# A change to a kernel

A Trainium2 kernel in raw Bass. Each change is traced through the code before it is run; then its result is given, and at the end why.

## The inputs

From the reference program:

~~~python
D_MODEL = 1024
BATCH = 1
SEQ = 512
DEPTH = 2
DEC_BATCH = 8
DEC_SEQ = 8
PAST_LEN = 1024
PAGE_SIZE = 128
LRU_WIDTH = 256
LRU_BLOCKS = 4
LRU_BW = LRU_WIDTH // LRU_BLOCKS
CONV_WIDTH = 4
LRU_C = 8.0
MLA_HEADS = 8
Q_RANK = 256
KV_RANK = 128
QK_NOPE = 64
QK_ROPE = 32
V_HEAD = 64
ROPE_THETA = 10000.0
Q_BLOCK = 128
GLA_HEADS = 4
GLA_DK = 32
GLA_DV = 64
GLA_GATE_RANK = 16
GLA_TAU = 16.0
GLA_CHUNK = 16
MLA_WIDTH = MLA_HEADS * V_HEAD
GLA_WIDTH = GLA_HEADS * GLA_DV
MIX_WIDTH = LRU_WIDTH + MLA_WIDTH + GLA_WIDTH
IN_SIZES = (LRU_WIDTH, LRU_WIDTH, Q_RANK, KV_RANK, QK_ROPE,
            GLA_HEADS * GLA_DK, GLA_HEADS * GLA_DK, GLA_WIDTH, GLA_GATE_RANK, GLA_WIDTH)
IN_COLS = sum(IN_SIZES)
N_GROUPS = 4
EXPERTS_PER_GROUP = 8
N_EXPERTS = N_GROUPS * EXPERTS_PER_GROUP
TOP_K = 2
D_EXPERT = 256
EPS = 1e-6
kernel_name = 'hymba_rglru_mla_gla_hmoe_step'
F32 = jnp.float32
~~~

The reference program's inputs, by name, type and shape:

~~~text
x_prompt: float32 [1, 512, 1024]
x_sample: float32 [8, 8, 1024]
cache_ckv: float32 [2, 80, 128, 128]
cache_kpe: float32 [2, 80, 128, 32]
page_table: int32 [8, 8]
state_conv: float32 [2, 8, 3, 256]
state_lru: float32 [2, 8, 256]
state_gla: float32 [2, 8, 4, 32, 64]
norm1_g: float32 [2, 1024]
w_in: float32 [2, 1024, 1712]
conv_w: float32 [2, 4, 256]
conv_b: float32 [2, 256]
lru_wa: float32 [2, 4, 64, 64]
lru_ba: float32 [2, 256]
lru_wi: float32 [2, 4, 64, 64]
lru_bi: float32 [2, 256]
lru_lambda: float32 [2, 256]
q_norm_g: float32 [2, 256]
w_uq: float32 [2, 256, 768]
kv_norm_g: float32 [2, 128]
w_uk: float32 [2, 128, 8, 64]
w_uv: float32 [2, 128, 8, 64]
gla_wa2: float32 [2, 16, 128]
gla_ba: float32 [2, 128]
gla_norm_g: float32 [2, 64]
out_norm_g: float32 [2, 1024]
w_out: float32 [2, 1024, 1024]
norm2_g: float32 [2, 1024]
router_wg: float32 [2, 1024, 4]
router_bg: float32 [2, 4]
router_we: float32 [2, 1024, 32]
router_be: float32 [2, 32]
w_gate: float32 [2, 32, 1024, 256]
w_up: float32 [2, 32, 1024, 256]
w_down: float32 [2, 32, 256, 1024]
final_norm_g: float32 [1024]
~~~

## The kernel

This version passes the check below. Parts that the changes do not touch are left out, as marked.

~~~python
from contextlib import ExitStack
import numpy as np
import concourse.bass as bass
from concourse import mybir
F32 = mybir.dt.float32
BF16 = mybir.dt.bfloat16
I32 = mybir.dt.int32
U32 = mybir.dt.uint32
ALU = mybir.AluOpType
ACT = mybir.ActivationFunctionType
AX_X = mybir.AxisListType.X
P = 128
DEPTH, D, SEQ, NB, NQ = 2, 1024, 512, 8, 8
NS = NB * NQ
T = SEQ + NS
TT = 5
KT = D // P
HALF = T // 2
PAGE, NPAGE = 128, 8
HEADS, NOPE, ROPE, VH = 8, 64, 32, 64
GH, GDK, GDV, CH = 4, 32, 64, 16
NCH = SEQ // CH
EXPERTS, GROUPS, EPG, DE = 32, 4, 8, 256
# ... lines 24 to 35 left out
_o = np.cumsum([0, 256, 256, 256, 128, 32, 128, 128, 256, 16, 256])
# ... lines 37 to 39 left out
Z_ORDER = [4, 5, 6, 7, 0, 1, 2, 3, 8, 9, 10, 11, 12, 13]
ATT_STEPS = HEADS * 4 + 4
STATE_STEPS = (0, 1, 2, 4, 6)
INTER_STEP = STATE_STEPS[-1] + 1
# ... lines 44 to 49 stand in the diff
def rows_of(t):
    return P if t < TT - 1 else NS
C_ID, C_TRI, C_ONE, C_BLK, C_BM = 0, 128, 256, 384, 512
C_EVEN, C_ODD, C_IOTA, C_CM, C_QM, C_TOK, C_RST = 768, 1344, 1920, 2048, 2064, 2068, 2078
C_HALF = 2078 + T
C_SEL = C_HALF + 1
C_END = C_SEL + P
M_CAUSAL, M_SAMPLE, M_ID = 0, 128, 384
M_END = 512
V_CW, V_CB, V_BA, V_BI, V_LAM, V_QN, V_KN, V_GB, V_GN, V_ON, V_SC, V_SL = (
    0, 8, 10, 12, 14, 16, 18, 19, 20, 21, 29, 77)
V_END = 93
def constants():
    c = np.zeros((P, C_END), np.float32)
    i = np.arange(P)
    c[:, C_ID:C_ID + P] = np.eye(P)
    c[:, C_TRI:C_TRI + P] = i[:, None] < i[None, :]
    c[:, C_ONE:C_ONE + P] = 1.0
    c[:, C_BLK:C_BLK + P] = (i[:, None] // GDV) == (i[None, :] // GDV)
    for j in range(2):
        head = 2 * j + i // GDV
        c[:, C_BM + j * P:C_BM + (j + 1) * P] = (i[:, None] // GDK == head[None, :]) * GDK ** -0.5
    pos = np.concatenate([np.arange(SEQ), np.tile(PAGE * NPAGE + np.arange(NQ), NB)]).astype(np.float32)
    half = ROPE // 2
    inv = (np.float32(10000.0) ** (-np.arange(half, dtype=np.float32) / half)).astype(np.float32)
    ang = pos[None, :] * inv[i % half][:, None]
    sign = np.where(i % ROPE < half, -1.0, 1.0)[:, None]
    co, si = np.cos(ang), np.sin(ang) * sign
    c[:, C_EVEN:C_EVEN + T] = np.concatenate([np.ones((NOPE, T)), co[0:ROPE], si[0:ROPE]])
    c[:, C_ODD:C_ODD + T] = np.concatenate([si[0:ROPE], co[0:ROPE], np.ones((NOPE, T))])
    c[:, C_SEL:C_SEL + P] = i[:, None] % ROPE == i[None, :] % ROPE
    c[:, C_IOTA:C_IOTA + P] = i[None, :]
    c[:, C_CM:C_CM + 8] = i[:, None] // CH == np.arange(8)[None, :]
    c[:, C_CM + 8:C_CM + 16] = i[:, None] // NQ == np.arange(8)[None, :]
    c[:, C_QM:C_QM + GH] = (i[:, None] // GDK == np.arange(GH)[None, :]) * GDK ** -0.5
    for k in range(2):
        c[:, C_TOK + k:C_TOK + 2 * TT:2] = i[:, None] + P * np.arange(TT)[None, :] + k * T - EMPTY
    c[:, C_HALF] = 2 * EMPTY + i // SLOTS
# ... lines 88 to 90 left out
    m = np.zeros((P, M_END), np.float32)
    m[:, M_CAUSAL:M_CAUSAL + P] = np.where(i[None, :] <= i[:, None], 0.0, NEG)
    b2, q = i // 64, i % NQ
    for p in range(4):
        kb, kk = np.arange(NS) // NQ, np.arange(NS) % NQ
        ok = (kb[None, :] == (2 * p + b2)[:, None]) & (kk[None, :] <= q[:, None])
        m[:, M_SAMPLE + p * NS:M_SAMPLE + (p + 1) * NS] = np.where(ok, 0.0, NEG)
    m[:, M_ID:M_ID + P] = np.eye(P)
# ... lines 99 to 115 left out
def psum_plan():
    keys = [("hn", t, g) for t in range(3) for g in range(2)]
    for m, h in z_steps():
# ... lines 119 to 123 left out
        if m == Z_X + 1:
            keys += [("qsum", 0), ("qsum", 1), ("kvsum", 0), ("kvsum", 1), ("kr", 0), ("kr", 1)]
            keys += [("gate", 0, k) for k in range(3)]
        if m == Z_Y + 1:
            keys += [("q", hd, h) for hd in range(HEADS) for h in range(2)]
            keys += [("gate", 1, k) for k in range(3)]
            keys += [("alpha", h) for h in range(2)]
            keys += [("kn", p) for p in range(4)]
        if m == Z_GV + 1:
            keys += [("vtok", n) for n in range(3)]
    keys += [("ktok", n) for n in range(2)]
    for s in range(ATT_STEPS):
        keys += list(attention_order(s))
        if s < 4:
            keys += [("v", s)]
        if s == 1:
            keys += [("qa", 0), ("qa", 1), ("ctok",), ("qp", 0), ("qp", 1)]
        if s in STATE_STEPS:
            keys += [("delta", STATE_STEPS.index(s))]
        if s == INTER_STEP:
            keys += [("inter", g) for g in range(3)]
        for p, at in enumerate(SAMPLE_AT):
            if s == at:
                keys += [("ss", p, k) for k in range(3)]
            if s == at + 3:
                keys += [("sp", p, k) for k in range(3)] + [("sv", p)]
            if s == at + 6:
                keys += [("svt", p)]
        if s in DP_STEPS:
            d = DP_STEPS.index(s)
            keys += [("dp", d, 0), ("dp", d, 1)]
            if d < NQ:
                keys += [("ds", d)]
        if s == GN_STEP:
            keys += [("gnorm", j, h) for j in range(2) for h in range(2)]
        if s == EARLY_STEP + 1:
# ... lines 160 to 169 stand in the diff
    place = {k: (n % 8, n // 8) for n, k in enumerate(plan)}
    assert len(place) == len(plan)
    uses = [sum(1 for b, _ in place.values() if b == k) for k in range(8)]
    with ExitStack() as ctx:
        def sb(name, shape, dt=F32):
            return ctx.enter_context(nc.sbuf_tensor(name, shape, dt))
        def sem(name):
            return ctx.enter_context(nc.semaphore(name))
        cst = sb("cst", [P, C_END])
        mask = sb("mask", [P, M_END], BF16)
        x = sb("x", [P, TT, D])
        vec = sb("vec", [P, V_END])
        sm = sb("sm", [P, 268])
        wlru = sb("wlru", [P, 4 * P])
        wa2 = sb("wa2", [P, P])
        wrt = sb("wrt", [P, KT * 36])
        rbias = sb("rbias", [P, 36])
        ra = sb("ra", [P, 4608])
        rb = sb("rb", [P, 4096])
        re = sb("re", [P, 15616])
        rf = sb("rf", [P, 5280])
        rg = sb("rg", [P, 12288])
        pages = sb("pages", [1, NB * NPAGE], I32)
        blocks = sb("blocks", [1, 128], I32)
        slots = sb("slots", [P, TABLE], U32)
        slot_now = [sb(f"slot_now{k}", [P, 1], U32) for k in range(2)]
        homes = sb("homes", [P, TABLE], U32)
        home_now = [sb(f"home_now{k}", [P, 1], U32) for k in range(2)]
        bank = [ctx.enter_context(nc.psum_tensor(f"bank{b}", [P, 512], F32)) for b in range(8)]
        ident, tri, ones, blk64 = (cst[:, k:k + P] for k in (C_ID, C_TRI, C_ONE, C_BLK))
        turn_by = [cst[:, k:k + T] for k in (C_EVEN, C_ODD)]
        sel = cst[:, C_SEL:C_SEL + P]
        iota = cst[:, C_IOTA:C_IOTA + P]
        idb = mask[:, M_ID:M_ID + P]
        def cut(region, at, *dims):
            n = int(np.prod(dims))
            v = region[:, at:at + n]
            if len(dims) == 1:
                return v
            names = "abcd"[:len(dims)]
            return v.rearrange(f"p ({' '.join(names)}) -> p {' '.join(names)}",
                               **{k: d for k, d in zip(names, dims)})
        hT = cut(ra, 0, KT, T)
        vt = cut(ra, 0, 4, HEADS * VH)
        pT = [cut(ra, 2048, 10, P), cut(ra, 3328, 10, P), cut(rf, 3900, 10, P)]
        xg = [cut(ra, 0, 512), cut(rf, 4096, 512)]
        ysb = [cut(rb, 512, 512), cut(rf, 4608, 512)]
        rows_now = wlru[:, :]
        win = cut(rb, 0, 4, KT, P)
        wout = [cut(rg, 0, KT, 512), cut(ra, 0, KT, 512)]
        xT = cut(rb, 0, 4, 2, SLOTS)
        act1 = cut(rb, 1024, P)
        act2 = cut(rb, 1280, P)
        actT = cut(rb, 1536, 2, SLOTS)
        warm = cut(rb, 1800, 1)
# ... lines 225 to 247 left out
        xs = cut(re, 12416, 2, D)
# ... lines 249 to 291 left out
        S = {n: sem(n) for n in names}
# ... lines 293 to 295 left out
        wout_in = [sem(f"wout{k}_in") for k in range(2)]
# ... lines 297 to 301 left out
        def begin(pe, L, key):
            b, n = place[key]
            if L * uses[b] + n > 0:
                pe.wait_ge(read[b], L * uses[b] + n)
            return bank[b]
        def done(ins, key):
            ins.then_inc(full[place[key][0]], 1)
        def take(eng, L, key):
            b, n = place[key]
            eng.wait_ge(full[b], L * uses[b] + n + 1)
            return bank[b]
        def give(ins, key):
            ins.then_inc(read[place[key][0]], 1)
        def after(eng, L, key):
            b, n = place[key]
            eng.wait_ge(read[b], L * uses[b] + n + 1)
        def steps(eng, name):
            count = [0]
            def link(ins):
                count[0] += 1
                ins.then_inc(S[name], 1)
                eng.wait_ge(S[name], count[0])
            return link
        halves = [slice(0, HALF), slice(HALF, T)]
        gaT = cut(re, 14592, T)
        eps_col = sm[:, 210:211]
        sums, rsums, peaks = (sm[:, k:k + 16] for k in (220, 236, 252))
        merged = [outA[:, 0, :], outA[:, 1, :]] + [outB[:, k, :] for k in range(4)] + [outC[:, 0, :], outC[:, 1, :]]
        x_in = [sem(f"x{t}_in") for t in range(TT)]
        rows_out = [sem(f"rows_out{k}") for k in range(2)]
# ... lines 332 to 338 stand in the diff
        r_gi, r_ei = (cut(rb, 380 + 40 * k, TT, 8).bitcast(U32) for k in range(2))
        r_gid, r_sum, r_two = (cut(rb, 460 + 5 * k, TT) for k in range(3))
        r_eid = cut(rb, 475, TT, 2)
        r_gone = cut(rb, 485, TT, GROUPS)
        r_diff = cut(rb, 505, TT, GROUPS + 1)
        r_any, r_rank, r_hi = (cut(rb, 530 + 160 * k, TT, EXPERTS) for k in range(3))
        r_h2, r_l2 = (cut(rb, 1010 + 10 * k, 2 * TT) for k in range(2))
        r_nb = cut(rb, 1062, EXPERTS)
        r_tot = cut(rb, 3800, TT, EXPERTS)
        r_tab = cut(rb, 1094, 100)
        r_pairs = cut(rb, 4000, 32)
        r_sel, r_prod = (cut(rb, 1200 + 320 * k, TT, 2, EXPERTS) for k in range(2))
        r_home, r_second = (cut(rb, 1200 + 160 * k, TABLE) for k in range(2))
        r_lo1 = cut(rb, 1840, 2 * TT, P)
        r_hi1 = cut(rb, 3120, 2 * TT, TABLE)
        def xs_free(eng, n, t):
            if n < 2 * DEPTH and n % 2 == 0 and t >= 2:
                take(eng, n // 2, ("hn", t - 2, 1))
            if n % 2 == 1 and n > 1:
# ... lines 358 to 369 stand in the diff
            even = eng.value_load(blocks[0:1, 66:67], min_val=0, max_val=DEPTH * (MAXBLK + 1))
            pairs = (eng.value_load(blocks[0:1, 65:66], min_val=EXPERTS, max_val=MAXBLK) + 1) >> 1
            return even, pairs
        def key_rows(eng, copy, L, p):
            bk, key = take(eng, L, ("kn", p)), ("kn", p)
            copy(kt[0:NOPE, 2 * p, :], bk[0:NOPE, :])
            give(copy(kt[NOPE:P, 2 * p + 1, :], bk[NOPE:P, :]), key)
        @block.sync
        def _(sp):
            for t in range(TT):
                src = a["x_prompt"][t * P:(t + 1) * P, :] if t < 4 else a["x_sample"]
                sp.dma_start(x[:rows_of(t), t, :], src).then_inc(x_in[t], 16)
                if t == 0:
                    sp.dma_start(gain, a["norm1_g"][0:1, :].to_broadcast([P, D])).then_inc(S["gain_in"], 16)
                if t == 1:
                    sp.dma_start(cst[:, :], a["cst"]).then_inc(S["const_in"], 16)
                    sp.dma_start(rf[:, 0:M_END], a["msk"]).then_inc(S["mask_in"], 16)
            sp.dma_start(pages[:, :], a["page_table"]).then_inc(S["mask_in"], 16)
            def load_gain(n, row):
                if n > 0:
                    sp.wait_ge(S["xs_ready"], TT * n)
                sp.dma_start(gain, row.to_broadcast([P, D])).then_inc(S["gain_in"], 16)
            for L in range(DEPTH):
# ... lines 393 to 395 left out
                for n, m in enumerate(Z_ORDER):
                    if n >= 4:
                        take(sp, L, ("z", Z_ORDER[n - 4], 1))
                    sp.dma_start(cut(rb, (n % 4) * 1024, 1024), a["win"][L, m]).then_inc(win_in[n % 4], 16)
                    if n == 4:
                        sp.dma_start(cut(re, 13568, 512), a["ukT"][L]).then_inc(S["uk_in"], 16)
                        sp.dma_start(uk, a["uk"][L]).then_inc(S["uk_in"], 16)
                        sp.dma_start(uv, a["w_uv"][L]).then_inc(S["uv_in"], 16)
                    if n == 3:
                        if L > 0:
                            sp.wait_ge(S["combined"], TT * L)
                        sp.dma_start(cut(re, 1152, 2048), a["wq"][L]).then_inc(S["wq_in"], 16)
# ... lines 408 to 410 left out
                        sp.dma_start(wrt[:, :], a["wrt"][L]).then_inc(S["router_in"], 16)
# ... lines 412 to 431 left out
                sp.dma_start(wout[0], wo_rows[:, :, 0:512]).then_inc(wout_in[0], 16)
                take(sp, L, ("pv", 3))
                sp.dma_start(wout[1], wo_rows[:, :, 512:1024]).then_inc(wout_in[1], 16)
# ... lines 435 to 440 left out
                def load_gate_up(e, s):
                    region, at = wgu_at[s]
                    sp.dma_start(cut(region, at, 4, 1024), expert_weights(e, slice(0, 4))).then_inc(wgu_in[s], 16)
# ... lines 444 to 463 stand in the diff
                if L + 1 < DEPTH:
                    load_gain(2 * L + 2, a["norm1_g"][L + 1:L + 2, :])
                else:
                    load_gain(2 * DEPTH, a["final_norm_g"].rearrange("(a d) -> a d", a=1))
                done_before = sp.value_load(blocks[0:1, 99:100], min_val=0, max_val=DEPTH * MAXBLK)
                def reload_slot(g, s):
# ... lines 470 to 472 left out
                    load_gate_up(g * RING + s, s)
                    load_down(g * RING + s, s)
# ... lines 475 to 483 left out
                for n in range(2 * TT):
                    t, k = n // 2, n % 2
                    r, at = rows_of(t), k * T + t * P
                    sp.dma_start(ygat[:r, n, :], y_rows[at:at + r, :]).then_inc(ygat_in[n], 16)
# ... lines 488 to 491 left out
            for t in range(TT):
                r = rows_of(t)
                sp.wait_ge(S["xs_ready"], TT * 2 * DEPTH + t + 1)
                dst = o["y_prompt"][t * P:(t + 1) * P, :] if t < 4 else o["y_sample"]
                sp.dma_start(dst, xs[:r, t % 2, :]).then_inc(y_out[t % 2], 16)
            sp.wait_ge(y_out[0], 48)
            sp.wait_ge(y_out[1], 32)
            for n in ("ckv_out", "kpe_out", "ctail_out", "lru_out"):
# ... lines 500 to 502 left out
        def _(pool):
            pool.wait_ge(S["mask_in"], 32)
            nc.gpsimd.tensor_copy(mask[:, :], rf[:, 0:M_END]).then_inc(S["mask_cast"], 1)
            pool.wait_ge(S["mask_cast"], 1)
            for L in range(DEPTH):
# ... lines 508 to 534 left out
                pool.dma_start(o["ckv"][L], ckvT).then_inc(S["ckv_out"], 16)
# ... lines 536 to 545 left out
                pool.dma_start(o["kpe"][L], kpeT[0:ROPE, :]).then_inc(S["kpe_out"], 16)
# ... lines 547 to 557 left out
                for n in range(4 * TT):
                    t, h = n // 4, n % 4
                    r, cm = rows_of(t), C_CM + (8 if t == TT - 1 else 0)
# ... lines 561 to 564 left out
                    nc.gpsimd.tensor_tensor(
                        gmsk[n % 8][:r, :].rearrange("p (c e) -> p c e", c=8),
                        vtok[:r, t, h * GDV:(h + 1) * GDV].unsqueeze(1).to_broadcast([r, 8, GDV]),
                        cst[:r, cm:cm + 8].unsqueeze(2).to_broadcast([r, 8, GDV]), ALU.mult) \
# ... lines 569 to 572 left out
                for d in range(1, CH):
# ... lines 574 to 580 left out
                        cumP[:, :, d:CH], cumP[:, :, 0:n], ALU.subtract)
                    if d < NQ:
                        n = NQ - d
                        last = nc.gpsimd.tensor_tensor(
# ... lines 585 to 593 stand in the diff
                def pause(cell):
                    nc.gpsimd.tensor_tensor(sm[0:1, cell:cell + 1], cst[0:1, 0:1], cst[0:1, 0:1], ALU.mult)
                def next_slots(k, block):
                    nc.gpsimd.tensor_copy(slot_now[k][:, :], slots[:, block]).then_inc(S["slot_copied"], 1)
# ... lines 598 to 638 left out
                    pause(217 + k)
        @block.scalar
        def _(act):
            link = steps(act, "scalar_steps")
# ... lines 643 to 653 stand in the diff
                    x_done(act, n, t)
                    link(fn(junk[:r, :], x[:r, t, :], ACT.Square, accum_out=sm[:r, t:t + 1]))
                    fn(sm[:r, 5 + t:6 + t], sm[:r, t:t + 1], ACT.Sqrt, scale=1.0 / D, bias=eps_col[:r]) \
                        .then_inc(S["ssq_ready"], 1)
# ... lines 658 to 663 stand in the diff
                    give(fn(dst, bk[:, 0:HALF], ACT.Ln, scale=1.0 / n, bias=eps_col), key)
                for key, dst, n, signal in what:
                    after(act, L, key)
                    fn(dst, dst, ACT.Exp, scale=-0.5).then_inc(S[signal], 1)
            xc, R, I, C, H = lru
            def gates(L, t):
# ... lines 670 to 674 left out
                for k, dst in ((0, R), (1, I)):
                    last = fn(dst[:, SEQ:].rearrange("p (b c) -> p b c", c=NQ + 1)[:, :, 1:],
                              bk[:, k * NS:(k + 1) * NS].rearrange("p (b q) -> p b q", q=NQ), ACT.Tanh,
# ... lines 678 to 692 left out
            for L in range(DEPTH):
                norm_sums(2 * L)
                for g in range(2):
                    half_out(L, "hn", TT - 1, g)
# ... lines 697 to 782 left out
                def squares(slots):
                    for n in slots:
                        fn(osq[:, n, :], merged[MERGE_ORDER[n]], ACT.Square).then_inc(S["osq_ready"], 1)
# ... lines 786 to 788 left out
                for s in range(ATT_STEPS):
# ... lines 790 to 815 left out
                    if s == 1:
                        for e in range(2):
                            bk = take(act, L, ("qa", e))
                            give(copy(qas[:, :, :].rearrange("p b (h e q) -> p e h b q", e=2, q=NQ)[:, e],
                                      bk[:, 0:4 * NS].rearrange("p (h b q) -> p h b q", b=NB, q=NQ)), ("qa", e))
                        bk = take(act, L, ("ctok",))
                        give(copy(ctok[:NS, :], bk[:NS, 0:P]), ("ctok",))
                        for e in range(2):
                            bk = take(act, L, ("qp", e))
                            give(copy(qp[:, :, :].rearrange("p b (h e q) -> p e h b q", e=2, q=NQ)[:, e],
                                      bk[:, 0:4 * NS].rearrange("p (h b q) -> p h b q", b=NB, q=NQ)), ("qp", e))
                    if s >= 10 and (s - 2) % 8 == 0:
# ... lines 828 to 831 left out
                        give(copy(spread, bk[:, :]), ("rs", p))
                    for p, at in enumerate(SAMPLE_AT):
                        if s == at + 1:
# ... lines 835 to 837 left out
                        if s == at + 3:
                            probabilities_out(p)
                        if s == at + 6:
# ... lines 841 to 847 left out
                        group_rstds(0, 2)
                act.wait_ge(S["out_b"], L + 1)
                for p in range(4):
                    after(act, L, ("pv", p))
# ... lines 852 to 859 stand in the diff
                def rows_transposed(n):
                    act.wait_ge(S["rows_turned"], n)
                    copy(xT, bank[0][:, :].rearrange("p (k h n) -> p k h n", k=4, h=2)).then_inc(S["xt_ready"], 1)
                done_before = act.value_load(blocks[0:1, 99:100], min_val=0, max_val=DEPTH * MAXBLK)
# ... lines 864 to 872 left out
        def _(dve):
            V = nc.vector
            link = steps(dve, "vector_steps")
            def norm_rows(n, tiles):
                dve.wait_ge(S["gain_in"], 16 * (n + 1))
# ... lines 878 to 884 stand in the diff
            link(V.memset(sm[:, :], 0.0))
            V.memset(eps_col, EPS).then_inc(S["final_ready"], 1)
            dve.wait_ge(S["final_ready"], 1)
            dve.wait_ge(S["const_in"], 16)
            for L in range(DEPTH):
                if L == 0:
                    norm_rows(0, range(TT))
# ... lines 892 to 1074 left out
                def inter_out(g):
                    bk, key = take(dve, L, ("inter", g)), ("inter", g)
                    n, at = (256, 256 * g) if g < 2 else (NS, SEQ)
                    give(V.tensor_copy(oacc[:, :, at:at + n], bk[:, 0:2 * n].rearrange("p (j n) -> p j n", j=2)), key)
                    after(dve, L, key)
                def chunked(v, n, at, k):
                    size, part = (CH, v[:, 0:SEQ]) if k == 0 else (NQ, v[:, SEQ:T])
# ... lines 1082 to 1145 left out
                def normed_groups(slots, ready):
                    dve.wait_ge(S["ors_ready"], 6 * L + ready)
                    for n in slots:
                        k, g = MERGE_ORDER[n], (0, 0, 2, 2, 1, 1, 1, 1)[n]
                        V.scalar_tensor_tensor(merged[k], merged[k], vec[:, V_ON + k:V_ON + k + 1], ors[:, g, :],
                                               ALU.mult, ALU.mult).then_inc(S["merged"], 1)
                products(0)
                for s in range(ATT_STEPS):
# ... lines 1154 to 1158 left out
                    if s > 0 and s % 8 == 0:
                        at = 8 * ((s // 8 - 1) % 2)
                        for w in range(s - 8, s):
                            after(dve, L, ("s", w // 4, w % 4))
                        V.reciprocal(rsums[:, at:at + 8], sums[:, at:at + 8]).then_inc(S["rs_ready"], 1)
# ... lines 1164 to 1168 left out
                    if s in STATE_STEPS:
                        states(STATE_STEPS.index(s))
                    if s + 1 in DP_STEPS[1:]:
                        products(DP_STEPS.index(s + 1))
# ... lines 1173 to 1176 left out
                    if s - 1 in DP_STEPS:
                        accumulate(DP_STEPS.index(s - 1))
                    for p, at in enumerate(SAMPLE_AT):
                        if s == at:
                            sample_max(p)
                        if s == at + 1:
                            sample_divide(p)
                        if s == at + 4:
# ... lines 1185 to 1189 left out
                    if s == GN_STEP + 1:
                        for j in range(2):
                            for h, cols in enumerate(halves):
# ... lines 1193 to 1197 left out
                        link(V.scalar_tensor_tensor(gout, gw, 1.0, gout, ALU.add, ALU.mult))
                        V.scalar_tensor_tensor(outC, gout, 0.5, oacc, ALU.mult, ALU.mult).then_inc(S["out_c"], 1)
                bk = take(dve, L, ("uvs",))
                give(V.tensor_copy(outB[:, :, SEQ:T], bk[:, 0:4 * NS].rearrange("p (j n) -> p j n", j=4)), ("uvs",))
# ... lines 1202 to 1219 stand in the diff
                bk = take(dve, L, ("logits",))
                V.tensor_tensor(r_log[:, 0:4, :], bk[:, 0:144].rearrange("p (t n) -> p t n", t=4),
                                rbias[:, :].unsqueeze(1).to_broadcast([P, 4, 36]), ALU.add)
                give(V.tensor_tensor(r_log[:NS, 4, :], bk[:NS, 144:180], rbias[:NS, :], ALU.add), ("logits",))
                after(dve, L, ("logits",))
# ... lines 1225 to 1234 left out
                for g in range(GROUPS):
                    part = r_log[:, :, GROUPS + EPG * g:GROUPS + EPG * (g + 1)]
                    link(V.tensor_tensor(r_part, part, r_gone[:, :, g:g + 1].to_broadcast([P, TT, EPG]), ALU.mult))
# ... lines 1238 to 1258 left out
                give(V.tensor_copy(r_tot, bk[:, 160:320].rearrange("p (t e) -> p t e", t=TT)), ("rank",))
# ... lines 1260 to 1337 left out
                for n in range(2 * TT):
                    t, k = n // 2, n % 2
                    r = rows_of(t)
# ... lines 1341 to 1346 left out
                    if k == 1:
                        dve.wait_ge(S["ygat_used"], 2 * TT * L + n + 1)
                        V.memset(sm[:, 205:206], 0.0).then_inc(S["combined"], 1)
                        if t > 0:
                            norm_rows(2 * L + 2, (t - 1,))
                norm_rows(2 * L + 2, (TT - 1,))
        @block.tensor
        def _(pe):
            mm, tr = nc.tensor.matmul, nc.tensor.transpose
            pe.wait_ge(S["const_in"], 16)
            pe.wait_ge(S["mask_cast"], 1)
# ... lines 1358 to 1364 stand in the diff
                            ins = tr(bk[:, k * P:k * P + r], normed(n, t)[:r, (4 * g + k) * P:(4 * g + k + 1) * P],
                                     ident[:r, :r])
                        done(ins, (kind, t, g))
            for L in range(DEPTH):
                transpose_rows(L, "hn", 2 * L, range(3))
                for t in range(3):
                    for g in range(2):
                        after(pe, L, ("hn", t, g))
                def gate_products(t):
# ... lines 1374 to 1376 left out
                    for k in range(2):
                        bk = begin(pe, L, ("gate", t, k))
                        done(mm(bk[:, :], wlru[:, (2 * k + t) * P:(2 * k + t + 1) * P], lru[0][:, 0:SEQ],
                                start=True, stop=True), ("gate", t, k))
                    bk = begin(pe, L, ("gate", t, 2))
                    for k in range(2):
                        ins = mm(bk[:, k * NS:(k + 1) * NS], wlru[:, (2 * k + t) * P:(2 * k + t + 1) * P], xcs,
                                 start=True, stop=True)
                    done(ins, ("gate", t, 2))
                for m, h in z_steps():
                    n = Z_ORDER.index(m)
                    if h == 1 and n == 0:
                        for t in range(3, TT):
                            for g in range(2):
                                after(pe, L, ("hn", t, g))
                    pe.wait_ge(win_in[n % 4], 16 * (L * WUSES[n % 4] + n // 4 + 1))
                    mrows, cols = 80 if m == Z_PE else P, halves[h]
                    bk = begin(pe, L, ("z", m, h))
                    for k in range(KT):
                        ins = mm(bk[:mrows, 0:HALF], win[:, n % 4, k, :mrows], hT[:, k, cols],
                                 start=k == 0, stop=k == KT - 1)
                    done(ins, ("z", m, h))
# ... lines 1399 to 1519 left out
                def sample_values(p):
                    for k in range(3):
                        after(pe, L, ("ss", p, k))
                    for k in range(3):
                        bk = begin(pe, L, ("sp", p, k))
                        if k < 2:
                            for j in range(4):
                                at = (4 * k + j) * P
# ... lines 1528 to 1581 left out
                for s in range(ATT_STEPS):
                    for key in attention_order(s):
                        kind, hd = key[0], key[1]
# ... lines 1585 to 1623 left out
                    for p, at in enumerate(SAMPLE_AT):
                        if s == at:
# ... lines 1626 to 1631 left out
                        if s == at + 3:
                            sample_values(p)
                        if s == at + 6:
                            sample_turn(p)
                    if s in DP_STEPS:
                        offset_sums(DP_STEPS.index(s))
# ... lines 1638 to 1644 left out
                bk = begin(pe, L, ("uvs",))
                for hd in range(HEADS):
                    ins = mm(bk[64 * (hd % 2):64 * (hd % 2) + 64, NS * (hd // 2):NS * (hd // 2 + 1)],
                             uv[:, hd * VH:(hd + 1) * VH], qas[:, :, NQ * hd:NQ * (hd + 1)], start=True, stop=True)
                done(ins, ("uvs",))
                def out_products(bk, n, t, slots):
                    r = rows_of(t)
                    for i in slots:
                        k = MERGE_ORDER[i]
                        if n == 0 and t == 0:
                            pe.wait_ge(S["merged"], 8 * L + i + 1)
# ... lines 1656 to 1685 stand in the diff
                for at, weights in ((0, tri), (TT * EXPERTS, ones)):
                    mm(bk[:, at:at + 128], weights, r_any[:, 0:4, :], start=True, stop=True)
                    ins = mm(bk[:, at + 128:at + 160], weights[:NS, :], r_any[:NS, 4, :], start=True, stop=True)
                done(ins, ("rank",))
                bk = begin(pe, L, ("table",))
                for n in range(2 * TT):
                    r = rows_of(n // 2)
                    pe.wait_ge(S["place_ready"], 2 * TT * L + n + 1)
                    ins = mm(bk[:, 0:TABLE], r_lo1[:r, n, :], r_hi1[:r, n, :], start=n == 0, stop=n == 2 * TT - 1)
                done(ins, ("table",))
                after(pe, L, ("table",))
                pe.wait_ge(S["route_ready"], L + 1)
                def rows_transpose(n):
                    pe.wait_ge(S["staged"], n)
                    for k in range(4):
                        ins = tr(bank[0][:, k * P:(k + 1) * P], rows_now[:, k * P:(k + 1) * P], ident)
# ... lines 1702 to 1704 left out
                def expert(g, s):
# ... lines 1706 to 1709 left out
                    with pe.Fori(0, count) as c:
                        pe.wait_ge(wgu_in[s], (g + loads) * 16)
                        pe.wait_ge(S["xt_ready"], ever + c + L + 1)
                        for k in range(KT):
                            for h in range(2):
                                ins = mm(bank[2][SLOTS * h:SLOTS * (h + 1), 0:DE], xT[:, k % 4, k // 4, :],
                                         wgu[s][:, k, h * DE:(h + 1) * DE], start=k == 0, stop=k == KT - 1)
# ... lines 1717 to 1719 left out
                        tr(bank[4][:, 0:P], act2, ident).then_inc(S["at_done"], 1)
# ... lines 1721 to 1736 left out
                for name in ("gu_done", "rows_turned", "at_done", "down_done"):
                    mm(bank[7][0:1, 0:1], ident[:, 0:1], ident[:, 0:1], start=True, stop=True).then_inc(S[name], 1)
# ... lines 1739 to 1745 left out
def lay_out(i):
    f = {k: np.asarray(v) for k, v in i.items()}
    cst, msk = constants()
# ... lines 1749 to 1751 left out
    down = f["w_down"].reshape(DEPTH, EXPERTS, 2, P, D).transpose(0, 1, 3, 2, 4).reshape(DEPTH, EXPERTS, P, 2 * D)
    d["w_moe"] = np.concatenate([gate_up, down], axis=3).reshape(DEPTH, EXPERTS, P, 6, D).transpose(0, 1, 3, 2, 4)
    d["w_uv"] = d["w_uv"].reshape(DEPTH, P, HEADS * VH)
    d["x_prompt"] = f["x_prompt"].reshape(SEQ, D)
    d["x_sample"] = f["x_sample"].reshape(NS, D)
    d["cst"], d["msk"] = cst, msk
    def cols(v):
        return np.moveaxis(v.reshape(DEPTH, -1, P), 1, 2)
    d["vecs"] = np.concatenate([
        cols(f["conv_w"]), cols(f["conv_b"]), cols(f["lru_ba"]), cols(f["lru_bi"]), cols(f["lru_lambda"]),
        cols(f["q_norm_g"]), cols(f["kv_norm_g"]), cols(f["gla_ba"]),
        cols(np.tile(f["gla_norm_g"], (1, 2))), cols(f["out_norm_g"]),
        cols(f["state_conv"].reshape(DEPTH, NB, 3, 2, P).transpose(0, 3, 1, 2, 4)),
        cols(f["state_lru"].reshape(DEPTH, NB, 2, P).transpose(0, 2, 1, 3)),
    ], axis=2)
    w = f["w_in"]
    pad = np.zeros((DEPTH, D, P - 2 * ROPE - 16), np.float32)
    kpe = w[..., K_PE:K_PE + ROPE]
    w = np.concatenate([
        w[..., X_LRU:C_Q + 256], w[..., C_KV:C_KV + P],
        kpe[..., 16:], kpe[..., :16], kpe, w[..., G_A:G_A + 16], pad,
        w[..., G_Q:G_V + 256], w[..., G_O:G_O + 256]], axis=2)
    d["win"] = w.reshape(DEPTH, KT, P, ZT, P).transpose(0, 3, 2, 1, 4).reshape(DEPTH, ZT, P, KT * P)
    q = f["w_uq"].reshape(DEPTH, 2, P, HEADS, NOPE + ROPE)
    pe = q[..., NOPE:]
    rot = np.concatenate([pe[..., 16:], pe[..., :16]], axis=-1)
    tiles = np.concatenate([q[..., :NOPE], pe, rot], axis=-1)
    tiles[:, :, :, 1::2] = np.concatenate([rot, pe, q[..., :NOPE]], axis=-1)[:, :, :, 1::2]
    d["wq"] = tiles.reshape(DEPTH, 2, P, HEADS * P).transpose(0, 2, 1, 3).reshape(DEPTH, P, 2048)
    d["uk"] = f["w_uk"].reshape(DEPTH, P, HEADS * NOPE)
    d["ukT"] = f["w_uk"].transpose(0, 2, 3, 1).reshape(DEPTH, 4, P, P).transpose(0, 2, 1, 3).reshape(DEPTH, P, 512)
    bd = np.zeros((DEPTH, P, 2, 2, P), np.float32)
    for g, name in enumerate(("lru_wa", "lru_wi")):
        for n in range(4):
            r = slice(64 * (n % 2), 64 * (n % 2) + 64)
            bd[:, r, g, n // 2, r] = f[name][:, n]
    d["wlru"] = bd.reshape(DEPTH, P, 512)
    wr = np.concatenate([f["router_wg"], f["router_we"]], axis=2)
    d["wrt"] = wr.reshape(DEPTH, KT, P, 36).transpose(0, 2, 1, 3).reshape(DEPTH, P, KT * 36)
    d["rbias"] = np.concatenate([f["router_bg"], f["router_be"]], axis=1)
    d["cache"] = np.concatenate([f["cache_ckv"], f["cache_ckv"].transpose(0, 1, 3, 2)], axis=3)
    d["cache_kpe"] = f["cache_kpe"].transpose(0, 1, 3, 2)
    d["page_table"] = f["page_table"].reshape(1, NB * NPAGE)
    d["state_gla"] = f["state_gla"].transpose(0, 2, 3, 1, 4).reshape(DEPTH, P, NB, GDV)
    return {k: np.ascontiguousarray(d[k]) for k in _INS}
def hand_back(r):
    y, ckv, kpe = r["y_prompt"].reshape(1, SEQ, D), r["ckv"].transpose(0, 2, 1), r["kpe"].transpose(0, 2, 1)
    conv = r["conv"].transpose(0, 3, 2, 1).reshape(DEPTH, 27, 256)
    lru = r["lru"].transpose(0, 3, 2, 1).reshape(DEPTH, 9, 256)
    return (
        y, r["y_sample"].reshape(NB, NQ, D),
        ckv[:, None, :SEQ], kpe[:, None, :SEQ],
        ckv[:, SEQ:].reshape(DEPTH, NB, NQ, P), kpe[:, SEQ:].reshape(DEPTH, NB, NQ, ROPE),
        conv[:, None, :3], conv[:, 3:].reshape(DEPTH, NB, 3, 256),
        lru[:, None, 0], lru[:, 1:],
        r["gla_p"].reshape(DEPTH, 1, GH, GDK, GDV),
        r["gla_s"].reshape(DEPTH, GH, GDK, NB, GDV).transpose(0, 3, 1, 2, 4),
    )
def kernel(**inputs):
# ... lines 1811 to 1814 left out
    a = {n: nc.dram_tensor(f"in_{n}", v.shape, mybir.dt.from_np(v.dtype), kind="ExternalInput").ap()
         for n, v in arrays.items()}
    o = {n: nc.dram_tensor(f"out_{n}", s, F32, kind="ExternalOutput").ap() for n, s in _OUTS.items()}
# ... lines 1818 to 1820 left out
~~~

## The check

Each version is built for the chip and then run in the instruction-level simulator with its race detector on. The run must end, and the outputs must be finite and agree with the reference within bounds. A version can fail by a data race, a semaphore race, a deadlock, NaN or inf, wrong values, a read of memory that it has not written, or a refusal by the build. The simulator fills memory that was never written with NaN and refuses most reads of bytes that still belong to an earlier tile.

## Change 1, to the kernel above

~~~diff
--- before.py
+++ after.py
@@ -44,6 +44,7 @@
 DP_STEPS = [INTER_STEP + 1 + d + d // 12 for d in range(CH)]
 SAMPLE_AT = (14, 19, 24, 29)
 EARLY_STEP = 30
+ROWS_ORDER = (4, 0, 1, 2, 3)
 MERGE_ORDER = (0, 1, 6, 7, 2, 3, 4, 5)
 NORM_GROUPS = {0: (0, 2, 256), 2: (2, 4, 256), 1: (4, 8, 512)}
 GN_STEP = DP_STEPS[-1] + 2
@@ -160,10 +161,10 @@
             keys += [("osum", g, h) for g in (0, 2) for h in range(2)]
     keys += [("uvs",)] + [("wo", 0, t) for t in range(3)]
     keys += [("osum", 1, h) for h in range(2)]
-    keys += [("wo", 0, t) for t in range(3, TT)] + [("wo", 1, t) for t in range(TT)]
-    keys += [("hm", t, g) for t in range(2) for g in range(2)] + [("logits",)]
-    keys += [("hm", t, g) for t in range(2, TT) for g in range(2)]
-    keys += [("rank",), ("table",)]
+    keys += [("wo", 0, 3), ("wos",)]
+    for n, t in enumerate(ROWS_ORDER[:4]):
+        keys += [("wo", 1, n), ("hm", t, 0), ("hm", t, 1)]
+    keys += [("lt", 0), ("hm", 3, 0), ("hm", 3, 1), ("lt", 1), ("logits",), ("rank",), ("table",)]
     return keys
 def hybrid_step(nc, a, o):
     plan = psum_plan()
@@ -332,7 +333,9 @@
         y_out = [sem(f"y_out{k}") for k in range(2)]
         ygat_in = [sem(f"ygat_in{k}") for k in range(2 * TT)]
         WUSES = [sum(1 for n in range(ZT) if n % 4 == k) for k in range(4)]
-        xs2 = [xs[:, 0, :], xs[:, 1, :], cut(rf, 0, D), cut(rf, 3510, D), cut(rf, 1206, D)]
+        xs2 = [xs[:, 0, :], xs[:, 1, :], cut(rf, 0, D), cut(rf, 3510, D), cut(re, 3072, D)]
+        hmT = [cut(re, 0, KT, 3 * P), cut(rb, 2048, KT, P + NS)]
+        lgT = cut(rb, 1200, T)
         acc = [0]
         r_log = cut(rb, 0, TT, 36)
         r_g, r_g8, r_e, r_e8, r_part = (cut(rb, 180 + 40 * k, TT, 8) for k in range(5))
@@ -358,12 +361,25 @@
                 eng.wait_ge(rows_out[t % 2], 16 * (n // 2) * (3 if t % 2 == 0 else 2))
             if n == 2 * DEPTH and t >= 2:
                 eng.wait_ge(y_out[t % 2], 16 * (t // 2))
+        def tiles(n):
+            return ROWS_ORDER if n % 2 == 1 else range(TT)
+        def turn(n, t):
+            return TT * n + (ROWS_ORDER.index(t) if n % 2 == 1 else t) + 1
+        def turned(kind, t, g):
+            r = rows_of(t)
+            if kind == "hn":
+                return hT[:, 4 * g:4 * g + 4, t * P:t * P + r]
+            at = t * P if t < 3 else (t - 3) * P
+            return hmT[t // 3][:, 4 * g:4 * g + 4, at:at + r]
         def normed(n, t):
             return xs2[t] if n % 2 == 1 else xs[:, t % 2, :]
         def x_done(eng, n, t):
             if n % 2 == 1:
-                after(eng, n // 2, ("wo", 0, t))
-                after(eng, n // 2, ("wo", 1, t))
+                if t == TT - 1:
+                    after(eng, n // 2, ("wos",))
+                else:
+                    after(eng, n // 2, ("wo", 0, t))
+                    after(eng, n // 2, ("wo", 1, t))
             elif n > 0:
                 eng.wait_ge(S["combined"], TT * (n // 2 - 1) + t + 1)
         def block_counts(eng):
@@ -444,20 +460,22 @@
                 def load_down(e, s):
                     region, at = wdn_at[s]
                     sp.dma_start(cut(region, at, 2, 1024), expert_weights(e, slice(4, 6))).then_inc(wdn_in[s], 16)
-                take(sp, L, ("wo", 0, TT - 1))
-                load_gate_up(0, 0)
-                load_down(0, 0)
-                take(sp, L, ("wo", 1, TT - 1))
-                for s in range(1, 4):
+                take(sp, L, ("wos",))
+                for s in range(2):
                     load_gate_up(s, s)
                     load_down(s, s)
+                take(sp, L, ("wo", 1, 3))
+                load_gate_up(3, 3)
+                load_down(3, 3)
+                load_gate_up(5, 5)
                 sp.wait_ge(rows_out[0], 48 * (L + 1))
+                take(sp, L, ("lt", 0))
+                load_gate_up(2, 2)
+                load_down(2, 2)
                 sp.wait_ge(rows_out[1], 32 * (L + 1))
-                take(sp, L, ("hm", TT - 1, 1))
+                take(sp, L, ("hm", 3, 1))
                 load_gate_up(4, 4)
                 load_down(4, 4)
-                take(sp, L, ("logits",))
-                load_gate_up(5, 5)
                 sp.wait_ge(S["route_ready"], L + 1)
                 take(sp, L, ("table",))
                 load_down(5, 5)
@@ -585,9 +603,9 @@
                             gdiff[:, d % 2, SEQ:SEQ + NB * n].rearrange("p (c n) -> p c n", n=n),
                             cumS[:, :, d:NQ], cumS[:, :, 0:n], ALU.subtract)
                     last.then_inc(S["diff_ready"], 1)
-                for t in range(TT):
+                for t in tiles(2 * L + 1):
                     r = rows_of(t)
-                    pool.wait_ge(S["xs_ready"], TT * (2 * L + 1) + t + 1)
+                    pool.wait_ge(S["xs_ready"], turn(2 * L + 1, t))
                     pool.dma_start(h_rows[t * P:t * P + r, :], xs2[t][:r, :]).then_inc(rows_out[t % 2], 16)
                 pool.wait_ge(rows_out[0], 48 * (L + 1))
                 pool.wait_ge(rows_out[1], 32 * (L + 1))
@@ -643,11 +661,11 @@
             copy, fn = nc.scalar.copy, nc.scalar.activation
             def half_out(L, kind, t, g=0):
                 bk, r = take(act, L, (kind, t, g)), rows_of(t)
-                give(copy(hT[:, 4 * g:4 * g + 4, t * P:t * P + r],
+                give(copy(turned(kind, t, g),
                           bk[:, :].rearrange("p (k n) -> p k n", k=4)[:, :, 0:r]), (kind, t, g))
             def norm_sums(n):
                 junk = cut(rb, 0, D) if n % 2 == 1 else cut(rg, 0, D)
-                for t in range(TT):
+                for t in tiles(n):
                     r = rows_of(t)
                     if n == 0:
                         act.wait_ge(x_in[t], 16)
@@ -658,6 +676,10 @@
                     if n % 2 == 0 and n < 2 * DEPTH and t >= 1:
                         half_out(n // 2, "hn", t - 1)
                         half_out(n // 2, "hn", t - 1, 1)
+                    if n % 2 == 1 and t < 3:
+                        half_out(n // 2, "hm", ROWS_ORDER[t])
+                    if n % 2 == 1 and t == 2:
+                        half_out(n // 2, "hm", 2)
             def rstds(L, *what):
                 for key, dst, n, signal in what:
                     bk = take(act, L, key)
@@ -852,8 +874,13 @@
                 squares(range(4, 8))
                 group_rstds(1)
                 norm_sums(2 * L + 1)
-                for t in range(TT):
-                    half_out(L, "hm", t)
+                bk = take(act, L, ("lt", 0))
+                copy(lgT[0:36, 0:3 * P], bk[0:36, 0:3 * P])
+                give(copy(lgT[64:100, 0:3 * P], bk[64:100, 0:3 * P]), ("lt", 0))
+                half_out(L, "hm", 3)
+                bk = take(act, L, ("lt", 1))
+                copy(lgT[0:36, 3 * P:T], bk[0:36, 0:P + NS])
+                give(copy(lgT[64:100, 3 * P:T], bk[64:100, 0:P + NS]), ("lt", 1))
                 act.wait_ge(S["sel_exp"], L + 1)
                 fn(r_diff, r_diff, ACT.Exp).then_inc(S["sel_exp_done"], 1)
                 act.wait_ge(S["route_ready"], L + 1)
@@ -878,7 +905,7 @@
                 for t in tiles:
                     r = rows_of(t)
                     xs_free(dve, n, t)
-                    dve.wait_ge(S["ssq_ready"], TT * n + t + 1)
+                    dve.wait_ge(S["ssq_ready"], turn(n, t))
                     link(V.reciprocal(sm[:r, 5 + t:6 + t], sm[:r, 5 + t:6 + t]))
                     V.scalar_tensor_tensor(normed(n, t)[:r, :], x[:r, t, :], sm[:r, 5 + t:6 + t], gain[:r, :],
                                            ALU.mult, ALU.mult).then_inc(S["xs_ready"], 1)
@@ -1202,18 +1229,32 @@
                 after(dve, L, ("uvs",))
                 V.tensor_copy(sm[:, 202:203], sm[:, 190:191]).then_inc(S["out_b"], 1)
                 normed_groups(range(4, 8), 6)
+                def add_rows(n, t):
+                    key = ("wo", n, t)
+                    bk, half = take(dve, L, key), x[:, t, 512 * n:512 * n + 512]
+                    give(V.tensor_tensor(half, half, bk[:, :], ALU.add), key)
+                def half_out(t):
+                    bk, r = take(dve, L, ("hm", t, 1)), rows_of(t)
+                    give(V.tensor_copy(turned("hm", t, 1), bk[:, :].rearrange("p (k n) -> p k n", k=4)[:, :, 0:r]),
+                         ("hm", t, 1))
+                for t in range(4):
+                    add_rows(0, t)
+                bk = take(dve, L, ("wos",))
                 for n in range(2):
-                    for t in range(TT):
-                        bk, r, key = take(dve, L, ("wo", n, t)), rows_of(t), ("wo", n, t)
-                        half = x[:r, t, 512 * n:512 * n + 512]
-                        give(V.tensor_tensor(half, half, bk[:r, :], ALU.add), key)
-                        if n == 1 and t > 0:
-                            norm_rows(2 * L + 1, (t - 1,))
-                norm_rows(2 * L + 1, (TT - 1,))
-                for t in range(TT):
-                    bk, r = take(dve, L, ("hm", t, 1)), rows_of(t)
-                    give(V.tensor_copy(hT[:, 4:8, t * P:t * P + r],
-                                       bk[:, :].rearrange("p (k n) -> p k n", k=4)[:, :, 0:r]), ("hm", t, 1))
+                    half = x[:NS, 4, 512 * n:512 * n + 512]
+                    ins = V.tensor_tensor(half, half, bk[NS * n:NS * (n + 1), :], ALU.add)
+                give(ins, ("wos",))
+                dve.wait_ge(S["ckv_out"], 16 * (L + 1))
+                dve.wait_ge(S["kpe_out"], 16 * (L + 1))
+                for n, t in enumerate(ROWS_ORDER[:4]):
+                    norm_rows(2 * L + 1, (t,))
+                    if n > 0:
+                        half_out(ROWS_ORDER[n - 1])
+                    if n == 3:
+                        half_out(2)
+                    add_rows(1, n)
+                norm_rows(2 * L + 1, (3,))
+                half_out(3)
                 link(V.memset(rb[:, 0:1200], 0.0))
                 link(V.memset(r_g, -3.0e38))
                 dve.wait_ge(S["router_in"], 32 * (L + 1))
@@ -1358,7 +1399,7 @@
             def transpose_rows(L, kind, n, tiles):
                 for t in tiles:
                     r = rows_of(t)
-                    pe.wait_ge(S["xs_ready"], TT * n + t + 1)
+                    pe.wait_ge(S["xs_ready"], turn(n, t))
                     for g in range(2):
                         bk = begin(pe, L, (kind, t, g))
                         for k in range(4):
@@ -1656,30 +1697,57 @@
                         ins = mm(bk[:r, :], merged[k][:, t * P:t * P + r], wout[n][:, k, :],
                                  start=i == 0, stop=i == 7)
                     return ins
+                def router_products(part):
+                    n = 3 * P if part == 0 else P + NS
+                    bk = begin(pe, L, ("lt", part))
+                    for k in range(KT):
+                        at = 64 * (k % 2)
+                        ins = mm(bk[at:at + 36, 0:n], wrt[:, 36 * k:36 * k + 36], hmT[part][:, k, :],
+                                 start=k < 2, stop=k >= KT - 2)
+                    done(ins, ("lt", part))
                 pe.wait_ge(wout_in[0], 16 * (L + 1))
                 begun = []
-                for t in range(TT):
+                for t in range(4):
                     if t == 3:
                         group_sums(1)
                     begun.append(begin(pe, L, ("wo", 0, t)))
                     out_products(begun[t], 0, t, range(0, 4))
-                for t in range(TT):
+                for t in range(4):
                     done(out_products(begun[t], 0, t, range(4, 8)), ("wo", 0, t))
                 pe.wait_ge(wout_in[1], 16 * (L + 1))
-                for t in range(TT):
-                    done(out_products(begin(pe, L, ("wo", 1, t)), 1, t, range(8)), ("wo", 1, t))
-                transpose_rows(L, "hm", 2 * L + 1, (0, 1))
+                bk = begin(pe, L, ("wos",))
+                for i, k in enumerate(MERGE_ORDER):
+                    for n in range(2):
+                        ins = mm(bk[NS * n:NS * (n + 1), :], merged[k][:, SEQ:T], wout[n][:, k, :],
+                                 start=i == 0, stop=i == 7)
+                done(ins, ("wos",))
                 pe.wait_ge(S["router_in"], 32 * (L + 1))
+                for n, t in enumerate(ROWS_ORDER[:4]):
+                    bk = begin(pe, L, ("wo", 1, n))
+                    if n == 3:
+                        out_products(bk, 1, n, range(5))
+                        transpose_rows(L, "hm", 2 * L + 1, (t,))
+                        done(out_products(bk, 1, n, range(5, 8)), ("wo", 1, n))
+                    else:
+                        done(out_products(bk, 1, n, range(8)), ("wo", 1, n))
+                        transpose_rows(L, "hm", 2 * L + 1, (t,))
+                for t in range(3):
+                    for g in range(2):
+                        after(pe, L, ("hm", t, g))
+                router_products(0)
+                transpose_rows(L, "hm", 2 * L + 1, (3,))
+                for t in (4, 3):
+                    for g in range(2):
+                        after(pe, L, ("hm", t, g))
+                router_products(1)
                 logits = begin(pe, L, ("logits",))
-                for t in range(TT):
-                    r = rows_of(t)
-                    after(pe, L, ("hm", t, 0))
-                    after(pe, L, ("hm", t, 1))
-                    for k in range(KT):
-                        ins = mm(logits[:r, 36 * t:36 * t + 36], hT[:, k, t * P:t * P + r], wrt[:, 36 * k:36 * k + 36],
-                                 start=k == 0, stop=k == KT - 1)
-                    if t + 2 < TT:
-                        transpose_rows(L, "hm", 2 * L + 1, (t + 2,))
+                for part in range(2):
+                    after(pe, L, ("lt", part))
+                    for t in range(3 * part, min(3 * part + 3, TT)):
+                        r = rows_of(t)
+                        for h in range(2):
+                            ins = mm(logits[:r, 36 * t:36 * t + 36], lgT[64 * h:64 * h + 36, t * P:t * P + r],
+                                     ident[64 * h:64 * h + 36, 64 * h:64 * h + 36], start=h == 0, stop=h == 1)
                 done(ins, ("logits",))
                 pe.wait_ge(S["sel_ready"], L + 1)
                 bk = begin(pe, L, ("rank",))
~~~

### Trace

1. The diff, hunk by hunk.
 - `ROWS_ORDER = (4, 0, 1, 2, 3)`: a new processing order for row tiles.
 - `psum_plan`: `("wos",)` replaces `wo,0,4` and `wo,1,4`; the `hm` keys interleave with `wo,1`; `lt,0` and `lt,1` are new.
 - `xs2[4]` moves to re 3072..4096; `hmT` takes re 0..3072 and rb 2048..3584; `lgT` takes rb 1200..1776.
 - Helpers `tiles`, `turn`, `turned`; `x_done` uses `wos` for tile 4.
 - SP: expert ring slots load on new conditions.
 - Pool: row stores follow the new order.
 - ACT: `half_out` into `turned`, `hm` copies inside `norm_sums`, `lt` copies into `lgT`.
 - DVE: `add_rows`, `wos` adds, waits on `ckv_out` and `kpe_out`, `norm_rows` in the new order, `half_out`.
 - PE: `router_products`, `wos` products, interleaved transposes, logits formed from `lgT` and `ident`.

2. Bank rotation. Number banks relative to `uvs` = 0. Then wo00..02 = 1..3, osum = 4,5, wo03 = 6, wos = 7, wo10 = 0, hm4 = 1,2, wo11 = 3, hm0 = 4,5, wo12 = 6, hm1 = 7,0, wo13 = 1, hm2 = 2,3, lt0 = 4, hm3 = 5,6, lt1 = 7, logits = 0, rank = 1, table = 2. PE begins in that order: `group_sums(1)` comes at t == 3 before `begin(wo,0,3)`, and wo13 is begun before the transpose of tile 2. The order matches the plan.

3. Can this rotation deadlock? wo13 needs hm(4,0) read by ACT, which happens in `norm_sums` at t = 0 after Square of tile 0; that needs wo10, already done. hm(2,0) needs hm(4,1) read by DVE, which is `half_out(4)` at n = 1. hm(2,1) needs wo11, read at n = 1. lt0 needs hm(0,0), read by ACT at t = 1. hm(3,0) needs hm(0,1), read by DVE at n = 2. lt1 needs hm(1,0), read at t = 2. No wait points forward.

4. The n = 3 knot. PE issues five products of wo13, then transposes tile 2, then finishes wo13. DVE runs `norm_rows(2)`, `half_out(1)`, `half_out(2)`, then `add_rows(1,3)`. Tile 2's sum of squares on ACT needs wo12, added by DVE at n = 2. ACT then copies hm(1,0) and hm(2,0) before waiting on wo13 for tile 3. Transpose 2 does not depend on the end of wo13, so all three engines advance.

5. Counts. `turn(1,4)` = 5+0+1 = 6, `turn(1,0)` = 7, `turn(1,3)` = 10. ACT emits `ssq_ready`, DVE emits `xs_ready` and Pool waits in that same order. `load_gain` waits for totals of five per norm and is unaffected. Rows 4, 0 and 2 give rows_out[0] 48 per layer; rows 1 and 3 give rows_out[1] 32. These agree with the waits.

6. `tiles` is also a parameter of `norm_rows` and `transpose_rows`. There `for t in tiles` uses the parameter and only `turn` is called, so the shadowing does no harm.

7. `wos`: outputs `bk[0:64]` and `bk[64:128]`, both 512 columns, K = 128. These are different column tiles in disjoint quadrants, each with its own start at i == 0. The Trainium skill's PSUM page clears written-bits per bank and quadrant, so neither start clears the other. DVE adds `x[:NS,4,...]` at partition 0 with PSUM at partition 64; only one operand is SBUF, so the rule on two SBUF inputs does not apply. The give on the second add covers the first, since the queue is in order.

8. `router_products`: even k goes to partitions 0..35, odd k to 64..99, with `start=k < 2` and stop at k >= 6. The quadrants are 0,1 against 2,3, each chain has four terms, and K is 128 for both. Sound. ACT copies exactly 36 + 36 rows into `lgT`, with columns 0..383 from part 0 and 384..575 from part 1. Every row later read is written.

9. Buffer reuse. `hmT[0]` is read by lt0; SP waits `rows_out[0]` and takes lt0 before loading slot 2. `hmT[1]` and `lgT` lie above the `memset(rb[:, 0:1200])`; `r_sel` at 1200 and `r_lo1` at 1840 are written after logits is full, hence after PE has read them. ACT's junk rb 0..1023 ends before `ssq_ready` of tile 3, which `norm_rows(3)` waits on. The slot addresses `wgu_at` and `wdn_at`, the places of `merged`, and the earlier tenants of re and rb are left out, so slots 0 and 1 after `wos` and the early tenants of `hmT` cannot be closed from print. DVE's waits on `ckv_out` and `kpe_out` precede the first write of `xs2[4]`, and through `xs_ready` the writes of `hmT`.

10. The logits products: `mm(logits[:r, 36 * t:...], lgT[64 * h:64 * h + 36, ...], ident[64 * h:64 * h + 36, 64 * h:64 * h + 36], start=h == 0, stop=h == 1)`. Values: h = 0 copies the even-k sum, h = 1 adds the odd-k sum, so arithmetic in program order is right. Shapes agree: K = 36, out r by 36.

11. Which rows of the array do they use? h = 0 has operands at partitions 0..35, h = 1 at 64..99. These are two different row tiles, issued back to back with no wait, into the same bank, the same quadrants and even the same elements. For t = 0: rows 0..35 and then 64..99 both write `logits[:128, 0:36]`. Does anything order them? Only the PE queue. The Trainium skill's PSUM page says different row tiles may not access one PSUM bank at the same time, that software must keep them apart, and that two such writes in one bank and quadrant raise `PSUM_COLLISION`, at four or more fp32 columns. Here there are 36. Its TensorE page says such tiles run concurrently, starting about 4 ns apart; completion in program order does not separate their writes.

12. Does the older code ever do this in print? The head-pair products go to separate banks: `("qa", e)` and `("qp", e)` are split by head parity, each read as `bk[:, 0:4 * NS]`, although 8 heads of 64 columns are 512 fp32 and would fit one bank. That is consistent with the rule being kept, though their products are left out. The column-tile pairs in steps 7 and 8 are the permitted kind; step 11 is not.

13. Weighing. Bank rotation, order of waits, counts and shapes close. The fault met is the pair of row tiles in the logits bank, ten matmuls per layer with no wait between them, which occurs on every schedule. What remains uncertain is whether the check reports a collision within one engine's queue; if it does not, the values come out right. The forecast is a PSUM bank conflict at the logits products.

Verdict before the run: it fails with a data race (chance of passing: 45 in 100).

### Result

The version failed with a data race.

~~~text
PsumBankConflict: PSUM bank conflict (core 0): PE WRITE(bank6) and the earlier PE WRITE(bank6) both use PSUM bank 6, partitions 0-31, and nothing orders them: the earlier instruction is PE instruction #1091 and engine PE is only synchronized with PE instructions through #1082. PSUM collision: two Tensor Engine matmuls from different row tiles (stationary operands at SBUF partitions 0 and 64, tiling mode 64x128) write the same PSUM bank quadrant (partitions 0-127 and 0-127) without ordering. The PE array runs different row tiles of one tiling mode concurrently; on trn2 this is NRT error 1004 (PSUM_COLLISION) at 4 or more fp32 columns per matmul and silently wrong sums at 1-2 columns.
Prior Instruction I-9618 :  PE Matmult wait:S[bank2_read]>=34 out=[dt.float32@bank6_set:[[512, 128], [1, 36]]] in=[dt.float32@cst_set:[[2783, 36], [1, 36]], dt.float32@rb_set+1200:[[4096, 36], [1, 128]]] start_tensor_calc=True stop_tensor_calc=False tile_size=(64, 128) tile_position=(0, 0) 
Current Instruction I-9619 :  PE Matmult out=[dt.float32@bank6_set:[[512, 128], [1, 36]]] in=[dt.float32@cst_set+178176:[[2783, 36], [1, 36]], dt.float32@rb_set+263344:[[4096, 36], [1, 128]]] start_tensor_calc=False stop_tensor_calc=True tile_size=(64, 128) tile_position=(64, 0) 
~~~

## Trying a fix

Step 11 found this: I-9618 reads `lgT` at partition 0, I-9619 at 64, and both write bank 6 unordered. A wait on the first product's completion is needed inside each pair. Alternating which half goes first leaves no row-tile switch between pairs.

~~~diff
--- before.py
+++ after.py
@@ -337,4 +337,5 @@
         hmT = [cut(re, 0, KT, 3 * P), cut(rb, 2048, KT, P + NS)]
         lgT = cut(rb, 1200, T)
+        half_logits = sem("half_logits")
         acc = [0]
         r_log = cut(rb, 0, TT, 36)
@@ -1746,7 +1747,10 @@
                     for t in range(3 * part, min(3 * part + 3, TT)):
                         r = rows_of(t)
-                        for h in range(2):
+                        for i, h in enumerate((t % 2, 1 - t % 2)):
                             ins = mm(logits[:r, 36 * t:36 * t + 36], lgT[64 * h:64 * h + 36, t * P:t * P + r],
-                                     ident[64 * h:64 * h + 36, 64 * h:64 * h + 36], start=h == 0, stop=h == 1)
+                                     ident[64 * h:64 * h + 36, 64 * h:64 * h + 36], start=i == 0, stop=i == 1)
+                            if i == 0:
+                                ins.then_inc(half_logits, 1)
+                                pe.wait_ge(half_logits, TT * L + t + 1)
                 done(ins, ("logits",))
                 pe.wait_ge(S["sel_ready"], L + 1)
~~~

The halves run 0,1,1,0,0,1,1,0,0,1, so every row-tile switch falls inside a pair, behind the wait. `half_logits` rises five times per layer, matching `TT * L + t + 1`. Each start precedes its own addition, and pairs already finished lose only written-bits. One more semaphore is a small risk; the larger one is a hidden fault, such as a ring load over a live buffer at left-out addresses. Chance of passing: 77 in 100.

The patched version passed the check.

The run confirms that a completion wait between the two halves of each pair, with the order of the halves alternating from pair to pair, satisfies the check, and that the later router code and both layers then finish with values in bounds; on a chip it was not run. The patch cures the fault. It keeps the two halves of a tile's logits apart, as one bank requires, and adds a semaphore and five waits per layer. No other printed pair needs mending.

## Why change 1 failed

The deciding rule stands on the Trainium skill's PSUM page: different row tiles may not access one bank at the same time, and software must order them. Order in the PE queue is not enough.

Before the change each logits product took `hT[:, k, ...]` and `wrt` over all 128 partitions, so every product of the accumulation used the same rows of the array.

The fault is real on a chip: the PSUM page measured error 1004 for such pairs at four or more fp32 columns, and here there are 36. This kernel on a chip: not run.

The trace in hindsight. The forecast was right, by the right cause. Steps 10 and 11 decided it, from the partition starts 0 and 64, the shared bank and the absence of a wait.

Step 13's "no wait between them" holds for the two halves of each tile. Between the sixth and the seventh of the ten matmuls stands `after(pe, L, ("lt", 1))`, but it waits for ACT's copies out of that bank and for no logits product. The ten matmuls made nine row-tile switches, five inside pairs and four between them, and no wait ordered any of the nine.

Step 12 leaned on left-out products and carried no weight in the finding. The result settles step 13's doubt: the checker does report two row tiles within the PE queue. The first result does not settle step 9's unseen slot addresses; the patched version keeps those loads and buffers, and its run met no fault there.

To carry over. When two matmuls of one tiling mode take their operands from different row tiles, such as those that start at partitions 0 and 64, check that they do not write the same bank and quadrant without an explicit drain or a wait for the first to complete, even as one accumulation group; split by output partitions over the same rows, the column tiles may share the bank.
